# A change to a kernel

A Trainium2 kernel in raw Bass. Each change is traced through the code before it is run; then its result is given, and at the end why.

## The inputs

From the reference program:

~~~python
D_MODEL = 1024
BATCH = 1
SEQ = 256
DEPTH = 1
N_MIXERS = 2
ATT_HEADS = 8
ATT_HEAD_DIM = D_MODEL // ATT_HEADS
MOBA_BLOCK = 256
MOBA_TOPK = 3
MOBA_QUERY_CHUNK = 32
MLSTM_HEADS = 8
MLSTM_DV = D_MODEL // MLSTM_HEADS
MLSTM_DQK = MLSTM_DV // 2
MLSTM_CHUNK = 64
GATE_SOFTCAP = 15.0
D_FF = 4 * D_MODEL
RMS_EPS = 1e-6
N_ATTN_LAYERS = (DEPTH + N_MIXERS - 1) // N_MIXERS
N_MLSTM_LAYERS = DEPTH // N_MIXERS
DEPTH_2 = 2
CHUNK = 64
Q_BLOCK = 128
HEAD_DIM = 64
CONV_WIDTH = D_MODEL // 2
LRU_WIDTH = D_MODEL // 2
CONV_GROUPS = CONV_WIDTH // HEAD_DIM
LRU_HEADS = LRU_WIDTH // HEAD_DIM
SHORT_CONV_K = 3
LRU_CONV_K = 4
RG_C = 8.0
SB_HEADS = D_MODEL // HEAD_DIM
D_FF_2 = ((8 * D_MODEL // 3 + 255) // 256) * 256
N_MOD = 6
EPS = 1e-6
_drawn_inputs = setup_inputs
def setup_inputs(seed=0):
    out = dict(first_inputs(seed))
    for name, value in second_inputs(seed + 1).items():
        if name != "x":
            out[name + "_2"] = value
    return out
def setup_inputs(seed=0):
    import zlib
    import numpy as np
    out = dict(_drawn_inputs(seed))
    spreads = {}
    factors = {'l0_ada_b_2': 2.716,
     'l0_mix_norm_2': 8.0,
     'l0_conv_b_b_2': 64.0,
     'l0_rg_a_w_2': 3.487,
     'l0_rg_a_b_2': 64.0,
     'l0_rg_x_b_2': 64.0,
     'l0_ffn_norm_2': 64.0,
     'l1_ada_b_2': 4.141,
     'l1_mix_norm_2': 64.0,
     'l1_q_norm_2': 64.0,
     'l1_k_norm_2': 64.0,
     'l1_ffn_norm_2': 64.0,
     'l1_w_qkv_2': 2.669,
     'l1_w_out_2': 2.672}
    for name, (base, spread) in spreads.items():
        noise = np.random.default_rng([zlib.crc32(name.encode()), seed]).standard_normal(out[name].shape)
        drawn = base * np.exp(spread * noise) if base else spread * noise
        out[name] = __import__('jax').numpy.asarray(drawn.astype(out[name].dtype))
    for name, factor in factors.items():
        out[name] = (out[name] * factor).astype(out[name].dtype)
    return out
~~~

## The kernel

This version passes the check below. Parts that the changes do not touch are left out, as marked.

~~~python
from contextlib import ExitStack
import concourse.bass as bass
from concourse import mybir
F32 = mybir.dt.float32
F32R = mybir.dt.float32r
ALU = mybir.AluOpType
ACT = mybir.ActivationFunctionType
AX = mybir.AxisListType
P = 128
TOK = 256
NT = TOK // P
D = 1024
KB = D // P
CH = 512
HALF = 256
UNIT = 2048
# ... lines 17 to 20 left out
HEADS = 8
# ... lines 22 to 30 left out
NJ_MLP = F_MLP // CH
NJ_SG = F_SG // 256
SC = P + TOK
U_QKV1 = 0
U_WO1 = U_QKV1 + 12
U_MLP = U_WO1 + 4
U_WIN = U_MLP + 4 * NJ_MLP
U_WOUT0 = U_WIN + 10
U_SG0 = U_WOUT0 + 4
U_QKV2 = U_SG0 + 3 * NJ_SG
U_WOUT1 = U_QKV2 + 12
U_SG1 = U_WOUT1 + 4
U_END = U_SG1 + 3 * NJ_SG
R_CONV_A, R_CONV_B, R_CONV_BIAS, R_RG_A, R_RG_X, R_LAMBDA, N_ROWS = 0, 3, 7, 8, 9, 10, 11
def steps(text):
# ... lines 46 to 53 stand in the diff
    P19 W1 S3 M3 D2 H23 C1 G3 L22 A3 P20 W2 S4 M4 D3 H24 C2 E4 G4 L23 A4 P21 W3 S5 V0 V1 M5 D4 H25 C3 G5 L24 A5 O0
    P22 W4 S6 V2 V3 M6 D5 H26 C4 G6 L25 A6 O1 P23 W5 S7 E5 M7 D6 H27 C5 G7 L26 A7 D7 P24 W6 H28 L27 C6
    P25 W7 L28 V4 V5 C7 O2 H29 L29 P26 V6 V7 O3 H30 L30 P27 H31 L31 P28 H32 P29 H33 P30""")
LRU_STEPS = steps("""B6 U0 H2 L2 U1 H3 E0 L3 M6 U2 H4 T0 L4 C0 B7 U3 H5 E1 L5 U4 H6 G0 L6 M7 U5 H7 G1 D0 E2
    L7 U6 H8 L8 D1 U7 H9 L9 Q0 E3 P0 U8 H10 Y0 L10 R0 J0 U9 H11 E4 L11 K0 U10 H12 Z0 L12 Z1
    U11 H13 L13 I0 U12 H14 U13""")
QKV_CHUNKS = (0, 2, 1, 3, 4, 5)
WIN_CHUNKS = (4, 3, 1, 2, 0)
OUT_LO_FIRST = ((0, 0), (1, 0), (0, 1), (1, 1))
# ... lines 63 to 65 left out
def block_program(nc, a, out):
    ctx = ExitStack()
    with ctx:
# ... lines 69 to 78 left out
        mod = sb("mod", [P, 6 * D])
# ... lines 80 to 83 left out
        aT_hi, aT_lo = aT[:, 0, :, :], aT[:, 1, :, :]
        hT_hi = sb("hT_hi", [P, 4, TOK], F32R)
        hT_lo = sb("hT_lo", [P, 4, TOK], F32R)
# ... lines 87 to 148 left out
        acc = ps("acc", [P, 4, CH])
        ub = ps("ub", [P, 2, CH])
        tp = ps("tp", [P, 2, CH])
# ... lines 152 to 157 left out
        def chunk_banks(ct):
            c = ct - T0["qkv2"]
            return tp[:, :, :] if c < 0 else acc[:, 2 * (c % 2):2 * (c % 2) + 2, :]
        def pair_out(p):
            bank = acc[:, p // 2, :] if p < 4 else ub[:, p // 2 - 2, :]
            return bank[:, (p % 2) * TOK:(p % 2 + 1) * TOK]
        def out_pairs(n):
            b = slice(2 * n, 2 * n + 2)
            if n < 2:
# ... lines 167 to 180 stand in the diff
            return apart[v][0] if v in apart else w_hi[:, v % SLOTS, :]
        def rest_part(v):
            return apart[v][1] if v in apart else w_lo[:, v % SLOTS, :]
        def ada_of(j, t):
            return 3 * (j % 2) + t
        def blocks_in(banks):
# ... lines 187 to 198 stand in the diff
        x_loaded = [sem("x_loaded0"), sem("x_loaded1")]
        rows_loaded = sem("rows_loaded")
# ... lines 201 to 205 left out
        hi_done = sem("hi_done")
        lo_done = sem("lo_done")
        w_used = sem("w_used")
# ... lines 209 to 214 left out
        mix_used = sem("mix_used")
# ... lines 216 to 219 left out
        ada_sum = sem("ada_sum")
        ada_out = sem("ada_out")
        pool_sum = sem("pool_sum")
# ... lines 223 to 231 left out
        sq_done = sem("sq_done")
        sq_half = sem("sq_half")
        var_done = sem("var_done")
        x_half = sem("x_half")
        norm_scaled = sem("norm_scaled")
        rstd_done = sem("rstd_done")
        xn_done = sem("xn_done")
        nT_done = sem("nT_done")
        n_hi = sem("n_hi")
        n_lo = sem("n_lo")
        x_ready = sem("x_ready")
# ... lines 243 to 253 left out
        s_ready = sem("s_ready")
# ... lines 255 to 257 left out
        pT_ready = sem("pT_ready")
        pT_copied = sem("pT_copied")
        o_ready = sem("o_ready")
        o_hi = sem("o_hi")
        o_lo = sem("o_lo")
# ... lines 263 to 283 left out
        post_scaled = sem("post_scaled")
# ... lines 285 to 320 left out
        def parts_to(u, i=None, per=0):
            return plus(2 * u, i, 2 * per)
        def hi_count(v, i=None, per=0):
            return plus(v + 1, i, 2 * per)
        block = ctx.enter_context(nc.Block())
        @block.sync
        def _(sp):
# ... lines 328 to 353 left out
            def load_ada(slot, rb, cols_of, before=None, i=None, per=0):
                if before is not None:
                    sp.wait_ge(ada_used, plus(before, i, per))
                layer, third = cols_of
                src = ada_w[layer][:, bass.ds(rb, 1), third * UNIT:(third + 1) * UNIT]
                sp.dma_start(ada_slot[slot].unsqueeze(1), src).then_inc(ada_loaded[slot], 16)
# ... lines 360 to 363 left out
            def load_gain(n):
                sp.dma_start(gain[:, n % 4, :], gains[n].partition_broadcast(P)).then_inc(gain_loaded[n], 16)
            def load_x(t):
                sp.dma_start(x[:, t, :], a["x"][0, t * P:(t + 1) * P, :]).then_inc(x_loaded[t], 16)
# ... lines 368 to 380 left out
            for dst, src in vectors:
                sp.dma_start(dst, src).then_inc(rows_loaded, 16)
# ... lines 383 to 386 left out
            sp.wait_ge(consts, 2)
# ... lines 388 to 391 left out
            for c in range(2, 6):
                for h in range(2):
# ... lines 394 to 398 left out
                    if c == 2 and h == 0:
                        sp.wait_ge(nT_done, 4)
                    for n in ((0, 1), (2, 3), (4,), (5,), (6, 7), (8,), (9, 10), (11,))[2 * (c - 2) + h]:
                        load_mix(n)
                for dst, src in small[4 * (c - 2):4 * (c - 1)]:
                    sp.dma_start(dst, src).then_inc(small_loaded, 16)
# ... lines 405 to 407 left out
            for n, (c, h) in enumerate(OUT_LO_FIRST):
                proj_half(U_WO1 + n, wo1, c * CH, h)
                for m in ((12, 13), (14,), (15,), ())[n]:
                    load_mix(m)
# ... lines 412 to 423 stand in the diff
                if j > 1:
                    load_ada(ada_of(j, 1), plus(j, i, 2), (0, 2), 3 * j - 4, i, 6)
                down(u + 3, down1, plus(4 * j - 2, i, 8), i, 8)
                if j > 1:
                    load_ada(ada_of(j, 2), plus(j - 2, i, 2), (1, 0), 3 * j - 4, i, 6)
# ... lines 429 to 434 left out
            sp.wait_ge(xn_done, 8)
# ... lines 436 to 443 left out
            sp.wait_ge(x_ready, 4)
            load_gain(7)
            def swiglu(layer):
# ... lines 447 to 457 left out
                if layer == 0:
                    sp.wait_ge(x_ready, 6)
# ... lines 460 to 477 left out
        def _(pool):
# ... lines 479 to 488 left out
            n_rstd = [0]
            n_half = [0]
            def half_var(t, h):
                n_half[0] += 1
                n_rstd[0] += 1
                pool.wait_ge(sq_half, n_half[0])
                pool.tensor_scalar(var[:, t:t + 1], half_sums[:, 2 * t + h:2 * t + h + 1], EPS, None,
                                   ALU.add).then_inc(var_done, 1)
            def rstd_halves():
                for t in range(NT):
                    n_half[0] += 1
                    n_rstd[0] += 1
                    pool.wait_ge(sq_half, n_half[0])
                    chained(pool.tensor_scalar(var[:, t:t + 1], half_sums[:, 2 * t:2 * t + 1], EPS, None, ALU.add))
                    pool.wait_ge(sq_done, n_rstd[0])
                    chained(pool.tensor_tensor(var[:, t:t + 1], half_sums[:, 2 * t + 1:2 * t + 2], var[:, t:t + 1], ALU.add))
                    pool.tensor_tensor(rstd[:, t:t + 1], var[:, t:t + 1], half[:, 0:1], ALU.pow).then_inc(rstd_done, 1)
            def partition_sums(src, dst, done, count, step):
                for n in range(src.shape[-1] // CH):
                    pool.wait_ge(done, count + step * n)
                    pool.partition_all_reduce(dst[:, n * CH:(n + 1) * CH], src[:, n * CH:(n + 1) * CH], P,
                                              bass.bass_isa.ReduceOp.add).then_inc(pool_sum, 1)
# ... lines 511 to 525 left out
            for lo, n, q0 in ((0, P, 0), (P, TOK, P)):
                part = neg_dist[:, lo:lo + n]
                pool.affine_select(out=part, in_=part, compare_op=ALU.is_ge, fill=NEG, base=q0,
# ... lines 529 to 531 left out
                    start_sums(0, n)
            pool.wait_ge(o_ready, HEADS)
# ... lines 534 to 542 stand in the diff
            half_var(1, 0)
            pool.wait_ge(ada_used, 22)
            partition_sums(G_F, G_F, w_used, parts_to(U_WIN + 5), 2)
            rstd_halves()
            pool.wait_ge(xn_done, 16)
# ... lines 548 to 554 stand in the diff
            rstd_halves()
            pool.wait_ge(ada_gain_done, 3)
# ... lines 557 to 567 left out
        def _(act):
# ... lines 569 to 578 left out
            def split_part(v, i=None, per=0):
                act.wait_ge(w_loaded[v % SLOTS], plus(16 * (v // SLOTS + 1), i, 16 * 2 * per // SLOTS))
                if v in held:
                    home_free(v)
                elif v in before_in_slot:
                    act.wait_ge(w_used, before_in_slot[v] + 1)
                elif v >= SLOTS:
# ... lines 586 to 592 stand in the diff
                elif held[v] < 2:
                    act.wait_ge(z_ready, HEADS)
                else:
                    act.wait_ge(wT_ready if held[v] == 3 else so_ready, HEADS)
            n_sq = [0]
            def row_square(t, src):
                n_sq[0] += 1
                act.activation(squares[:, t, :], src, ACT.Square, accum_out=sums[:, t:t + 1]).then_inc(sq_done, 1)
            def half_rstd(t, h, first):
                n_sq[0] += 1
                act.wait_ge(sq_done, n_sq[0])
                act.wait_ge(var_done, first)
                chained(act.activation(log_var[:, t:t + 1], half_sums[:, 2 * t + h:2 * t + h + 1], ACT.Ln,
                                       bias=var[:, t:t + 1]))
                act.activation(rstd[:, t:t + 1], log_var[:, t:t + 1], ACT.Exp, scale=-0.5).then_inc(rstd_done, 1)
            def half_square(t, h, src, done):
                act.activation(squares[:, t, h * CH:(h + 1) * CH], src, ACT.Square, scale=D ** -0.5,
                               accum_out=half_sums[:, 2 * t + h:2 * t + h + 1]).then_inc(done, 1)
            n_norm = [0]
            def norm(u):
# ... lines 613 to 625 left out
                norm_hi(k, 1)
            def norm_hi(k, t, groups=(0, 1)):
                for g in groups:
                    act.wait_ge(nT_done, 4 * k + 2 * t + g + 1)
                    act.activation(aT_hi[:, 4 * g:4 * g + 4, t * P:(t + 1) * P],
# ... lines 631 to 637 stand in the diff
                if ct >= 2:
                    act.wait_ge(cT1, ct - 1)
                act.activation(tokbuf[:, ct % 2, 0, :], bank, ACT.Copy).then_inc(chunk_a, 1)
            def copy_features(u, bank, dst, b):
                act.wait_ge(w_used, parts_to(u + 2))
# ... lines 643 to 647 left out
            def copy_v(u, n):
                act.wait_ge(w_used, parts_to(u + 2))
                act.activation(vtok[:, 0, n * CH:(n + 1) * CH], acc[:, 2 * n, :], ACT.Copy).then_inc(v_a, 1)
            act.dma_start(gain[0:1, 0, :], gains[0].rearrange("(a n) -> a n", a=1)).then_inc(gain_loaded[0], 16)
            def first_norm(u):
# ... lines 653 to 655 left out
                for t in range(NT):
                    act.wait_ge(x_loaded[t], 16)
                    row_square(t, x[:, t, :])
                    act.wait_ge(sq_done, n_sq[0])
                    chained(act.activation(log_var[:, t:t + 1], sums[:, t:t + 1], ACT.Ln, scale=1.0 / D, bias=eps[:, 0:1]))
                    act.activation(rstd[:, t:t + 1], log_var[:, t:t + 1], ACT.Exp, scale=-0.5).then_inc(rstd_done, 1)
# ... lines 662 to 670 left out
            for step, n in ATT_STEPS:
                if step == "H":
                    split_hi(U_QKV1 + n)
                elif step == "X":
# ... lines 675 to 677 left out
                    act.activation(silu_c[:, :], ub[:, 0, 64:64 + KB], ACT.Silu).then_inc(cols_done, 1)
# ... lines 679 to 696 left out
                elif step == "W":
                    act.wait_ge(pT_ready, n + 1)
                    act.activation(probT[:, n, :], tp[:, n % 2, 0:SC], ACT.Copy).then_inc(pT_copied, 1)
                elif step == "V":
                    act.wait_ge(o_ready, n + 1)
                    act.activation(aT_hi[:, n, :], o_bank[n][:, 0:TOK], ACT.Copy).then_inc(o_hi, 1)
            def mlp_norm(u):
                n_norm[0] += 1
                act.wait_ge(tile0_first, 1)
                half_square(0, 0, acc[:, 0, :], sq_half)
# ... lines 707 to 735 stand in the diff
                split_hi(u + 3)
                act.wait_ge(h_T, 1)
                act.activation(hT_hi[:, :, :].rearrange("p (a b) n -> p a b n", a=2), blocks_in(acc[:, 0:2, :]),
                               ACT.Copy).then_inc(hT_hi_done, 1)
            def mlp_slice(u, j, i=None):
                split_hi(u + 2, i, 8)
                act.wait_ge(w_used, parts_to(u + 1, i, 8))
                act.wait_ge(h_ready, plus(j, i, 2))
                act.activation(gbuf[:, 0:2, :], ub[:, :, TOK:], ACT.Copy).then_inc(m_rest, 1)
                split_hi(u + 3, i, 8)
                act.wait_ge(w_used, parts_to(u + 2, i, 8))
                act.activation(gbuf[:, 2:4, :], tp[:, :, TOK:], ACT.Copy).then_inc(m_rest, 1)
# ... lines 748 to 760 left out
                act.wait_ge(w_used, parts_to(u + 4, i, 8))
                act.activation(hT_hi[:, :, :], hbuf, ACT.Copy).then_inc(hT_hi_done, 1)
# ... lines 763 to 770 left out
            def win_norm(u):
# ... lines 772 to 775 left out
                half_square(0, 1, acc[:, 1, :], sq_done)
                half_rstd(0, 1, 5)
                act.wait_ge(x_half, 3)
                half_square(0, 0, x[:, 0, 0:CH], sq_half)
                act.wait_ge(x_ready, 3)
                half_square(0, 1, x[:, 0, CH:D], sq_done)
# ... lines 782 to 788 stand in the diff
                split_part(2 * u + 2)
                split_part(2 * u + 3)
                act.wait_ge(x_half, 4)
                half_square(1, 0, x[:, 1, 0:CH], sq_half)
                act.wait_ge(x_ready, 4)
                half_square(1, 1, x[:, 1, CH:D], sq_done)
# ... lines 795 to 799 left out
            for step, n in LRU_STEPS:
                if step == "H":
                    split_hi(U_WIN + n)
                elif step == "B":
                    if n == 6:
                        act.wait_ge(ada_used, 22)
                        act.dma_start(ada_slot[0], ada_w[1][:, n, 0:UNIT]).then_inc(ada_loaded[0], 16)
                    else:
                        act.wait_ge(cT1, T0["win"] + 1)
                        act.dma_start(ada_last, ada_w[1][:, n, 0:UNIT]).then_inc(ada_loaded[2], 16)
                elif step == "E" and n == 1:
                    act.wait_ge(w_used, parts_to(U_WIN + 4))
# ... lines 812 to 817 left out
                elif step == "E":
                    act.wait_ge(w_used, parts_to(U_WIN + 2 * n + 2))
                    b = 4 * WIN_CHUNKS[n]
                    banks = ub[:, :, :] if n == 4 else acc[:, 2 * (n % 2):2 * (n % 2) + 2, :]
# ... lines 822 to 946 left out
        def _(dve):
# ... lines 948 to 957 left out
            def split_part(v, i=None, per=0):
                dve.wait_ge(hi_done, hi_count(v, i, per))
                dve.tensor_tensor(rest_part(v), w_raw[:, v % SLOTS, :], rounded_part(v).bitcast(F32),
                                  ALU.subtract).then_inc(lo_done, 1)
# ... lines 962 to 966 left out
            n_norm, n_rstd = [0], [0]
            def norm_scale(t, g):
                chained(dve.tensor_tensor(xn[:, t, :], x[:, t, :], g, ALU.mult))
            def norm_rows(t, g, shift):
                n_rstd[0] += 1
                dve.wait_ge(rstd_done, n_rstd[0])
                src, op, by = (x[:, t, :], ALU.mult, g) if shift is None else (xn[:, t, :], ALU.add, shift)
                for g in range(2):
                    c = slice(g * CH, (g + 1) * CH)
                    dve.scalar_tensor_tensor(xn[:, t, c], src[:, c], rstd[:, t:t + 1], by[:, c], ALU.mult,
                                             op).then_inc(xn_done, 1)
            def norm_lo(t, q):
                k = n_norm[0]
                n_norm[0] += t * q
                dve.wait_ge(n_hi, 4 * k + 2 * t + q + 1)
                part = (slice(None), slice(4 * q, 4 * q + 4), slice(t * P, (t + 1) * P))
                bank_lo(aT_lo[part], aT_hi[part], norm_banks(k, t)[q].rearrange("p (b n) -> p b n", n=P)).then_inc(n_lo, 1)
            half = slice(0, CH), slice(CH, D)
            def scaled(t, h, g):
                c = half[h]
                return dve.tensor_tensor(xn[:, t, c], acc[:, 2 * t + h, :], g[:, c], ALU.mult)
            def added(t, h):
                c = half[h]
                return dve.scalar_tensor_tensor(x[:, t, c], xn[:, t, c], rstd[:, t:t + 1], x[:, t, c], ALU.mult, ALU.add)
            def gained(t, h, g):
# ... lines 992 to 1030 stand in the diff
                    gained(t, 0, g)
                    dve.wait_ge(x_ready, 3 + t)
                    gained(t, 1, g).then_inc(norm_scaled, 1)
                dve.wait_ge(sq_half, 5)
                scaled(0, 0, g_post)
                dve.wait_ge(sq_done, n_rstd[0] + 1)
                scaled(0, 1, g_post).then_inc(post_scaled, 1)
                residual(0)
                dve.wait_ge(half_done, 2)
                scaled(1, 0, g_post).then_inc(post_scaled, 1)
                dve.wait_ge(norm_scaled, 1)
                norm_rows(0, g, shift)
                dve.wait_ge(sq_half, 7)
                scaled(1, 1, g_post).then_inc(post_scaled, 1)
# ... lines 1045 to 1055 left out
            def gate(t, g, n=None):
                part = columns(n)
                chained(dve.tensor_tensor(xn[:, t, part], acc_tile(t)[:, part], g[:, part], ALU.mult))
            def add_gated(t, n=None):
                part = columns(n)
# ... lines 1061 to 1064 left out
            def gated_out(n, u_end, g_mod):
# ... lines 1066 to 1068 left out
                gated(0, g_mod, 0).then_inc(x_ready, 1)
                dve.wait_ge(tile0_done, n + 1)
                gated(0, g_mod, 1).then_inc(x_ready, 1)
                dve.wait_ge(half_done, n + 1)
                gated(1, g_mod, 0).then_inc(x_ready, 1)
                dve.wait_ge(last_half, 1)
                for c, done, count in ((2, quarter_done, 1), (3, w_used, parts_to(u_end))):
                    part = slice(c * TOK, (c + 1) * TOK)
# ... lines 1077 to 1101 left out
            def ada(slot, loads, third, col, before, i=None, per=0, step=0, src=None, dst=None):
# ... lines 1103 to 1105 left out
                part = mod[:, third * UNIT:(third + 1) * UNIT] if dst is None else dst
                dve.scalar_tensor_tensor(part, ada_slot[slot] if src is None else src, silu_c[:, bass.ds(col, 1)], part,
                                         ALU.mult, ALU.add).then_inc(ada_used, 1)
            def ada_mix(n):
# ... lines 1110 to 1115 left out
                part = mod[:, n % 2 * D:(n % 2 + 1) * D]
                dve.scalar_tensor_tensor(part, mix_slot[n % 6], silu_c[:, n // 2:n // 2 + 1], part,
                                         ALU.mult, ALU.add).then_inc(mix_used, 1)
            def ada_gain(layer, c, done, count):
                dve.wait_ge(done, count)
                g = 4 + 2 * layer + (c == 4)
                dve.wait_ge(gain_loaded[g], 16)
                part = mod[:, c * D:(c + 1) * D]
                dve.scalar_tensor_tensor(part, part, 1.0, gain[:, g % 4, :], ALU.add, ALU.mult).then_inc(ada_gain_done, 1)
# ... lines 1125 to 1226 left out
            def mlp_first(u):
# ... lines 1228 to 1232 left out
                bank_lo(hT_lo[:, :, :].rearrange("p (a b) n -> p a b n", a=2),
                        hT_hi[:, :, :].rearrange("p (a b) n -> p a b n", a=2), blocks_in(acc[:, 0:2, :])).then_inc(hT_lo_done, 1)
                ada_third(0, 0)
            def mlp_sum(j, h, i=None):
                part = gbuf[:, 2 * h:2 * h + 2, :]
                dve.wait_ge(m_rest, plus(2 * j + h - 1, i, 4))
                dve.tensor_tensor(part, part, (ub, tp)[h][:, :, 0:TOK], ALU.add).then_inc(m_sum, 1)
            def mlp_second(u):
# ... lines 1241 to 1250 left out
                bank_lo(hT_lo[:, :, :], hT_hi[:, :, :], hbuf).then_inc(hT_lo_done, 1)
                ada_third(1, 1)
            def mlp_slice(u, j, i=None):
# ... lines 1254 to 1271 left out
                bank_lo(hT_lo[:, :, :], hT_hi[:, :, :], hbuf).then_inc(hT_lo_done, 1)
            mlp_first(U_MLP)
            mlp_second(U_MLP + 2)
            dve.wait_ge(ada_bias, 16 * 4)
            with dve.Fori(0, (NJ_MLP - 4) // 2) as i:
                for q in range(2):
                    mlp_slice(U_MLP + 6 + 4 * q, 2 + q, i)
# ... lines 1279 to 1285 stand in the diff
            win_norm(U_WIN, gain[:, 3, :], G_M, SH_M)
            def conv_last(dst, src, row, width, bias):
# ... lines 1288 to 1300 left out
            for step, n in LRU_STEPS:
                if step == "L":
                    split_lo(U_WIN + n)
                elif step == "E" and n == 0:
                    copy_chunk(U_WIN, acc[:, 1, :], T0["win"])
                elif step == "T":
                    copy_T(uT, T0["win"], 4 * WIN_CHUNKS[n])
                elif step == "M" and n == 6:
                    ada(0, 5, 0, n, 22, dst=mod_next)
# ... lines 1310 to 1316 stand in the diff
                elif step == "D" and n == 0:
                    dve.wait_ge(lru_i, 1)
# ... lines 1319 to 1357 left out
            def swiglu(layer):
                u, j0, g0 = SG_U[layer], H0[layer], S0[layer]
                def hidden_lo(j, i=None):
                    dve.wait_ge(hT_hi_done, plus(j0 + j + 1, i, 2))
                    b = hT_blocks(j)
                    bank_lo(hT_lo[:, b, :], hT_hi[:, b, :], sg_h).then_inc(hT_lo_done, 1)
                def first():
                    split_lo(u + 2)
                    dve.wait_ge(act_h, j0 + 1)
                    dve.tensor_tensor(sg_h, sg_silu, tp[:, :, TOK:], ALU.mult).then_inc(h_ready, 1)
# ... lines 1368 to 1370 left out
                    bank_lo(hT_lo[:, b, :], hT_hi[:, b, :], blocks_in(acc[:, 0:1, :])[:, 0]).then_inc(hT_lo_done, 1)
                def one(v, j, i=None, third=None):
# ... lines 1373 to 1380 left out
                    dve.tensor_tensor(sg_gate, sg_gate, ub[:, :, 0:TOK], ALU.add).then_inc(g_sum, 1)
# ... lines 1382 to 1389 left out
                    dve.tensor_tensor(sg_up, sg_up, tp[:, :, 0:TOK], ALU.add).then_inc(u_sum, 1)
# ... lines 1391 to 1401 left out
                for third in range(2):
# ... lines 1403 to 1405 left out
                        dve.wait_ge(ada_bias_last, 16)
                    with dve.Fori(0, (NJ_SG - 3) // 4) as i:
# ... lines 1408 to 1414 stand in the diff
            gated_norm(3, (half_done, 3), (half_done, 4), U_QKV2, gate_ffn, G_M, SH_M)
            dve.wait_ge(small_loaded, 16 * 8)
# ... lines 1417 to 1442 left out
            for step, n in STICK_STEPS:
# ... lines 1444 to 1456 left out
                elif step == "A":
                    stick_left_of(n)
# ... lines 1459 to 1465 stand in the diff
                    bank_lo(lo, hi, bank).then_inc(so_lo, 1)
# ... lines 1467 to 1473 stand in the diff
            def part_ready(v, i=None, per=0):
                pe.wait_ge(lo_done, plus(v + 1, i, 2 * per))
            def project_tile(v, t, k, outp, op_hi, op_lo, start, stop):
                wh, wl, q = rounded_part(v), rest_part(v), slice(t * P, (t + 1) * P)
# ... lines 1478 to 1605 left out
                        last.then_inc(half_done, 1)
            n_norm = [0]
# ... lines 1608 to 1614 stand in the diff
                                            ident[:, :])
                    last.then_inc(nT_done, 1)
            def project_T(u, h, banks, i=None, per=0):
                for q in range(2):
                    v = 2 * u + q
                    part_ready(v, i, per)
# ... lines 1621 to 1642 left out
            def entry(u, banks, behind_T0, before_T1, tile1_out=0):
                k = n_norm[0]
                n_norm[0] += 1
                def products(t, p, op, w, begin=False, end=False):
                    part = w(2 * u + p)
                    for n in range(2):
                        last = pe.matmul(banks[t], op[:, 2 * p + n, t * P:(t + 1) * P], part[:, n * CH:(n + 1) * CH],
                                         start=begin and n == 0, stop=end and n == 1)
                    return last
                norm_T(k, 0)
                behind_T0()
                for t in range(NT):
                    hi, lo = rounded_part, rest_part
                    if t == 1 and tile1_out:
                        pe.wait_ge(ada_out, tile1_out)
                    for p, w in ((0, hi), (1, hi), (0, lo), (1, lo), (2, hi), (3, hi)):
                        pe.wait_ge(n_hi, 4 * k + 2 * t + 1 + p // 2)
                        if t == 0 and w is hi:
                            pe.wait_ge(hi_done, hi_count(2 * u + p))
                        elif t == 0:
                            part_ready(2 * u + p)
                        products(t, p, aT_hi, w, p == 0 and w is hi)
                    if t == 0:
                        for p in range(4):
                            if p == 2:
                                before_T1()
                                norm_T(k, 1)
                            pe.wait_ge(n_lo, 4 * k + 1 + p // 2)
                            products(0, p, aT_lo, rounded_part)
                    else:
                        pe.wait_ge(n_lo, 4 * k + 3)
                        for p in range(2):
                            products(1, p, aT_lo, rounded_part).then_inc(w_used, 1)
                pe.wait_ge(n_lo, 4 * k + 4)
                for p in range(2, 4):
                    part_ready(2 * u + p)
                    products(0, p, aT_hi, rest_part, end=p == 3)
                    products(1, p, aT_hi, rest_part)
                    products(1, p, aT_lo, rounded_part, end=p == 3).then_inc(w_used, 1)
            def entry_rests_last(u, banks, gated=False):
# ... lines 1683 to 1686 left out
                def products(t, p, op, w, begin=False, end=False):
                    part, blocks = w(2 * u + p), 4 if gated else 2
                    width = HALF if gated else CH
                    out = banks[t][:, HALF * (p // 2):HALF * (p // 2 + 1)] if gated else banks[t]
                    for n in range(blocks):
                        b = 4 * (p % 2) + n if gated else 2 * p + n
                        last = pe.matmul(out, op[:, b, t * P:(t + 1) * P], part[:, n * width:(n + 1) * width],
                                         start=begin and n == 0, stop=end and n == blocks - 1)
                    return last
# ... lines 1696 to 1708 left out
                for pair in ((0, 1), (2, 3)):
# ... lines 1710 to 1712 left out
                    for p in pair:
                        part_ready(2 * u + p)
                        products(0, p, aT_hi, rest_part, end=p == 3)
                        products(1, p, aT_hi, rest_part, end=p == 3).then_inc(w_used, 1)
            def first_entry(u, banks):
                n_norm[0] += 1
                def products(t, p, op, w, begin=False, end=False):
                    part = w(2 * u + p)
                    for n in range(2):
                        last = pe.matmul(banks[t], op[:, 2 * p + n, t * P:(t + 1) * P], part[:, n * CH:(n + 1) * CH],
                                         start=begin and n == 0, stop=end and n == 1)
                    return last
                norm_T(0, 0)
                for p in range(2):
                    pe.wait_ge(n_hi, 1)
                    pe.wait_ge(hi_done, hi_count(2 * u + p))
# ... lines 1729 to 1731 left out
                pe.wait_ge(n_lo, 1)
# ... lines 1733 to 1737 left out
                pe.wait_ge(n_hi, 2)
                pe.wait_ge(hi_done, hi_count(2 * u + 2))
                products(0, 2, aT_hi, rounded_part)
                pe.wait_ge(n_hi, 3)
# ... lines 1742 to 1744 left out
                pe.wait_ge(n_lo, 2)
                products(0, 2, aT_lo, rounded_part)
                pe.wait_ge(n_lo, 3)
                for p in range(2):
                    products(1, p, aT_lo, rounded_part).then_inc(w_used, 1)
                pe.wait_ge(n_hi, 4)
# ... lines 1751 to 1754 left out
                pe.wait_ge(n_lo, 4)
                products(1, 2, aT_lo, rounded_part).then_inc(w_used, 1)
                pe.wait_ge(hi_done, hi_count(2 * u + 3))
                for t in range(NT):
                    products(t, 3, aT_hi, rounded_part)
                    products(t, 3, aT_lo, rounded_part)
                part_ready(2 * u + 3)
# ... lines 1762 to 1769 stand in the diff
                    for t in range(NT):
                        q = (b % 2) * TOK + t * P
# ... lines 1772 to 1777 left out
            def out_last(u, order, lo_count=0, ahead=False):
# ... lines 1779 to 1782 left out
                if ahead:
# ... lines 1784 to 1789 left out
                    pe.wait_ge(*ahead)
# ... lines 1791 to 1857 left out
            for step, n in ATT_STEPS:
# ... lines 1859 to 1867 left out
                elif step == "U" and n >= 12:
                    pe.wait_ge(o_lo, 8 if n >= 14 else 4)
# ... lines 1870 to 1876 stand in the diff
                        pe.transpose(ub[:, 0, 16 * b:16 * b + N_ROWS], rows[:, b * P:(b + 1) * P], ident[0:N_ROWS, 0:N_ROWS])
                    pe.transpose(ub[:, 0, 64:64 + KB], c_rows[:, :], ident[0:KB, 0:KB]).then_inc(cols_T, 1)
# ... lines 1879 to 1883 left out
                elif step == "S":
                    if n == 0:
                        pe.wait_ge(cols_done, 2)
                    pe.wait_ge(cT_a, C0["qkv1"] + (4 if n >= HEADS // 2 else 2))
                    pe.wait_ge(cT_v, C0["qkv1"] + (4 if n >= HEADS // 2 else 2))
                    if n >= 2:
                        pe.wait_ge(s_max, n - 1)
                    scores(n, qkT[:, n, :], qkT[:, HEADS + n, :]).then_inc(s_ready, 1)
                elif step == "W":
# ... lines 1893 to 1897 left out
                    weights_T(n, prob[:, n % 4, :]).then_inc(pT_ready, 1)
                    weights = n + 1
                elif step == "V":
                    pe.wait_ge(v_a, 2)
                    pe.wait_ge(v_v, 2)
                    pe.wait_ge(pT_copied, HEADS if n >= 6 else n + 1)
                    if n >= 4:
                        pe.wait_ge(s_max, HEADS)
                    f = slice(n * DH, (n + 1) * DH)
                    weighted(o_bank[n][:, 0:TOK], probT[:, n, :], vtok[:, 0, f], vtok[:, 1, f]).then_inc(o_ready, 1)
            ub_banks = ub[:, 0, :], ub[:, 1, :]
            tp_banks = tp[:, 0, :], tp[:, 1, :]
            def ada_sums(n0, n1):
                for n in range(n0, n1):
# ... lines 1912 to 1921 stand in the diff
                    pe.wait_ge(m_sum, plus(2 * j - 3, i, 4))
                project_T_wide(u, ub_banks, i, 8)
# ... lines 1924 to 1937 left out
                mlp_slice(j)
            pe.wait_ge(hT_lo_done, NJ_MLP)
# ... lines 1940 to 1953 stand in the diff
                    if c == 3:
                        pe.wait_ge(lru_gelu, 1)
                    if c == 4:
                        pe.wait_ge(lru_i, 1)
                    project_T(U_WIN + n, n % 2, ub_banks if c == 4 else [acc[:, 2 * (c % 2) + p, :] for p in range(2)])
# ... lines 1959 to 2090 left out
~~~

## The check

Each version is built for the chip and then run in the instruction-level simulator with its race detector on. The run must end, and the outputs must be finite and agree with the reference within bounds. A version can fail by a data race, a semaphore race, a deadlock, NaN or inf, wrong values, a read of memory that it has not written, or a refusal by the build. The simulator fills memory that was never written with NaN and refuses most reads of bytes that still belong to an earlier tile.

## Change 1, to the kernel above

~~~diff
--- before.py
+++ after.py
@@ -46,8 +46,8 @@
     return [(s[0], int(s[1:])) for s in text.split()]
 ATT_STEPS = steps("""L1 U0 H2 L2 U1 H3 E0 L3 U2 H4 T0 L4 U3 H5 L5 E1 X0 G0 G1 U4 H6 L6 Y0 U5 H7 E2 S0 L7 G2 G3 G4 U6 H8 A0 S1 L8
     U7 H9 E3 L9 W0 A1 S2 U8 H10 W1 G5 L10 A2 S3 G6 U9 H11 E4 W2 L11 A3 S4 G7 U10 H12 W3 G8 L12 A4 S5 G9
-    U11 E5 A5 W4 S6 V0 V1 V2 V3 S7 W5 H13 L13 A6 A7 G10 G11 U12 W6 W7 V4 V5 V6 V7 H14 L14 G12 U13 H15 J30 G13 J31 G14
-    G15 U14 H16 L16 U15""")
+    U11 E5 A5 W4 S6 V0 V1 V2 V3 S7 W5 H13 L13 A6 A7 G10 G11 U12 W6 W7 V4 V5 V6 V7 H14 L14 G12 U13 H15 J30 J31 G13 G14
+    G15 U14 H16 U15""")
 STICK_STEPS = steps("""H4 L4 H5 L5 Q0 R0 N0 H6 L6 H7 L7 P4 H8 L8 P5 T0 B0 H9 L9 P6 H10 L10 P7 Q1 R1 N1 H11 L11 P8 H12 L12
     P9 T1 B1 H13 L13 P10 H14 L14 P11 Q2 R2 N2 H15 L15 P12 H16 L16 P13 T2 B2 H17 L17 P14 H18 L18 P15 K0 Q3 R3 N3 H19
     P16 S0 M0 L19 G0 H20 A0 P17 T3 S1 M1 H21 D0 L20 G1 A1 P18 W0 S2 M2 D1 B3 H22 C0 G2 L21 A2
@@ -167,14 +167,13 @@
                 return acc[:, n, :].rearrange("p (b n) -> p b n", n=TOK), hT_hi[:, b, :], hT_lo[:, b, :]
             return ub[:, n - 2, :].rearrange("p (b n) -> p b n", n=TOK), aT_hi[:, b, :], aT_lo[:, b, :]
         def sum_bank(m):
-            return (tp[:, 1, :] if m < 4 else acc[:, 1, :], ub[:, 0, :], ub[:, 1, :], acc[:, 2, :])[m % 4]
+            return (acc[:, 1, :], ub[:, 0, :], ub[:, 1, :], acc[:, 2, :])[m % 4]
         def flat(h):
             return h.rearrange("p b n -> p (b n)")
-        apart = {2 * u + 1: tuple(flat(part) for part in pair) for u, pair in (
-            (U_WO1 + 2, (hT_hi[:, :, :], hT_lo[:, :, :])),
-            (U_WIN - 2, (aT_hi[:, 4:KB, :], aT_lo[:, 4:KB, :])))}
-        held = {2 * u + n: homes[n] for u, homes in ((U_WOUT0 + 2, (3, 2, 1, 0)), (U_QKV2 - 2, (3, 2, 0, 1)),
-                                                     (U_WOUT1 + 2, (0, 1, 3, 2))) for n in range(4)}
+        apart = {2 * (U_WIN - 2) + 1: (flat(aT_hi[:, 4:KB, :]), flat(aT_lo[:, 4:KB, :]))}
+        held = {2 * u + n: homes[n] for u, homes in ((U_WO1 + 2, (0, 1, 3, 2)), (U_WOUT0 + 2, (3, 2, 1, 0)),
+                                                     (U_QKV2 - 2, (3, 2, 0, 1)), (U_WOUT1 + 2, (0, 1, 3, 2)))
+                for n in range(4)}
         apart.update({v: (hold[:, 2 * n, :], hold[:, 2 * n + 1, :]) for v, n in held.items()})
         before_in_slot = {v + SLOTS: v - SLOTS for v in apart}
         def rounded_part(v):
@@ -187,12 +186,10 @@
             return banks.rearrange("p a (b n) -> p a b n", n=TOK)
         def blocks_of(banks):
             return banks.rearrange("p a (b n) -> p b a n", n=TOK)
-        NORMS_T = 3, 5
+        NORMS_T = 1, 3, 5
         def norm_banks(k, t):
             if k in NORMS_T:
                 return [acc[:, 2 * t, :], acc[:, 2 * t + 1, :]]
-            if k == 1:
-                return [acc[:, 0, :], acc[:, 1, :]]
             if k == 2:
                 return [tp[:, 0, :], tp[:, 1, :]]
             return [ub[:, 0, :], ub[:, 1, :]] if t else [tp[:, 0, :], tp[:, 1, :]]
@@ -412,12 +409,15 @@
             proj(U_MLP, up1, 0)
             sp.wait_ge(o_ready, HEADS)
             sp.wait_ge(mix_used, 16)
-            for j in range(2):
-                for t in range(2):
-                    load_ada(ada_of(j, t), j, (0, 1 + t))
+            for t in range(2):
+                load_ada(ada_of(0, t), 0, (0, 1 + t))
             def mlp_slice(j, i=None):
                 u = U_MLP + 4 * j - 2
                 proj_T(u, up1, plus(j * CH, i, 2 * CH), i, 8)
+                if j == 1:
+                    sp.wait_ge(w_used, parts_to(U_MLP))
+                    for t in range(2):
+                        load_ada(ada_of(1, t), 1, (0, 1 + t))
                 if j > 1:
                     load_ada(ada_of(j, 0), plus(j, i, 2), (0, 1), 3 * j - 4, i, 6)
                 down(u + 2, down1, plus(4 * j - 4, i, 8), i, 8)
@@ -534,9 +534,11 @@
             pool.wait_ge(mix_used, 11)
             start_sums(1, 0, mod_next)
             half_var(0, 0)
-            half_var(1, 0)
             half_var(0, 0)
             half_var(1, 0)
+            half_var(1, 0)
+            pool.wait_ge(mix_used, 16)
+            partition_sums(mod[:, 0:UNIT], mod[:, 0:UNIT], w_used, parts_to(U_MLP + 12), 8)
             half_var(0, 0)
             half_var(0, 0)
             half_var(1, 1)
@@ -548,7 +550,7 @@
             start_sums(1, 1)
             partition_sums(GATE_F, gate_ffn, ada_used, 24, 0)
             partition_sums(mod_next[:, 0:D], mod[:, 0:D], ada_used, 24, 0)
-            pool.wait_ge(pool_sum, 4)
+            pool.wait_ge(pool_sum, 8)
             start_sums(1, 2, done=ada_bias_last)
             partition_sums(mod_next[:, D:UNIT], mod[:, D:UNIT], w_used, parts_to(U_SG0 + 12), 12)
             partition_sums(mod[:, UNIT:2 * UNIT], mod[:, UNIT:2 * UNIT], ada_used, 32, 2)
@@ -586,7 +588,12 @@
                     act.wait_ge(w_used, plus(v - SLOTS + 1, i, 2 * per))
                 act.activation(rounded_part(v), w_raw[:, v % SLOTS, :], ACT.Copy).then_inc(hi_done, 1)
             def home_free(v):
-                if v < U_SG0 * 2:
+                if v < U_MLP * 2:
+                    if held[v] < 2:
+                        act.wait_ge(s_ready, HEADS)
+                    else:
+                        act.wait_ge(pT_ready if held[v] == 3 else o_ready, HEADS)
+                elif v < U_SG0 * 2:
                     act.wait_ge(lru_ya if held[v] == 0 else lru_yb, 1)
                 elif v < U_QKV2 * 2:
                     act.wait_ge(w_used, parts_to(U_SG0))
@@ -631,7 +638,7 @@
                                    norm_banks(k, t)[g].rearrange("p (b n) -> p b n", n=P), ACT.Copy).then_inc(n_hi, 1)
             def ada_parts(n0, n1):
                 for n in range(n0, n1):
-                    act.wait_ge(ada_sum, n + 1)
+                    act.wait_ge(ada_sum, n - 3)
                     act.activation(mod[:, n * CH:(n + 1) * CH], sum_bank(n), ACT.Copy).then_inc(ada_out, 1)
             def copy_chunk(u, bank, ct):
                 act.wait_ge(w_used, parts_to(u + 2))
@@ -707,29 +714,28 @@
                 act.wait_ge(tile0_done, 1)
                 half_square(0, 1, acc[:, 1, :], sq_done)
                 half_rstd(0, 1, 1)
-                act.wait_ge(w_used, parts_to(u - 1))
-                half_square(1, 0, acc[:, 2, :], sq_half)
+                split_part(2 * u + 2)
                 act.wait_ge(x_half, 1)
                 half_square(0, 0, x[:, 0, 0:CH], sq_half)
                 act.wait_ge(x_ready, 1)
                 half_square(0, 1, x[:, 0, CH:D], sq_done)
-                half_rstd(0, 1, 3)
+                half_rstd(0, 1, 2)
                 act.wait_ge(post_scaled, 2)
+                half_square(1, 0, acc[:, 2, :], sq_half)
+                act.wait_ge(w_used, parts_to(u))
                 half_square(1, 1, acc[:, 3, :], sq_done)
-                half_rstd(1, 1, 2)
-                norm_hi(1, 0)
-                split_part(2 * u + 2)
-                split_part(2 * u + 3)
+                norm_hi(1, 0, (0,))
+                half_rstd(1, 1, 3)
+                norm_hi(1, 0, (1,))
                 act.wait_ge(x_half, 2)
                 half_square(1, 0, x[:, 1, 0:CH], sq_half)
                 act.wait_ge(x_ready, 2)
                 half_square(1, 1, x[:, 1, CH:D], sq_done)
                 half_rstd(1, 1, 4)
-                ada_parts(0, 2)
+                split_part(2 * u + 3)
                 norm_hi(1, 1)
             mlp_norm(U_MLP)
             def mlp_first(u):
-                ada_parts(2, 4)
                 split_hi(u + 2)
                 act.wait_ge(w_used, parts_to(u + 2))
                 act.activation(gtok, tp[:, :, :], ACT.Relu).then_inc(act_h, 1)
@@ -782,7 +788,7 @@
                 half_rstd(0, 1, 6)
                 act.wait_ge(w_used, parts_to(u))
                 half_square(1, 1, acc[:, 3, :], sq_half)
-                act.wait_ge(post_scaled, 4)
+                act.wait_ge(post_scaled, 5)
                 half_square(1, 0, acc[:, 2, :], sq_done)
                 half_rstd(1, 0, 7)
                 norm_hi(2, 0)
@@ -992,39 +998,39 @@
                 c = half[h]
                 return dve.tensor_tensor(xn[:, t, c], x[:, t, c], g[:, c], ALU.mult)
             def mlp_norm(u, g_post, g):
+                def residual(t):
+                    n_rstd[0] += 1
+                    dve.wait_ge(rstd_done, n_rstd[0])
+                    dve.wait_ge(post_scaled, 1 + 2 * t)
+                    added(t, 0).then_inc(x_half, 1)
+                    added(t, 1).then_inc(x_ready, 1)
                 dve.wait_ge(sq_half, 1)
                 scaled(0, 0, g_post)
                 dve.wait_ge(sq_done, n_rstd[0] + 1)
                 scaled(0, 1, g_post).then_inc(post_scaled, 1)
-                n_rstd[0] += 1
-                dve.wait_ge(rstd_done, n_rstd[0])
-                dve.wait_ge(post_scaled, 1)
-                added(0, 0).then_inc(x_half, 1)
-                added(0, 1).then_inc(x_ready, 1)
-                dve.wait_ge(sq_half, 2)
-                scaled(1, 0, g_post)
-                dve.wait_ge(w_used, parts_to(u))
-                scaled(1, 1, g_post).then_inc(post_scaled, 1)
+                residual(0)
+                dve.wait_ge(w_used, parts_to(u - 1))
+                scaled(1, 0, g_post).then_inc(post_scaled, 1)
+                split_part(2 * u)
                 dve.wait_ge(x_ready, 1)
                 norm_rows(0, g, None)
-                n_rstd[0] += 1
-                dve.wait_ge(rstd_done, n_rstd[0])
-                dve.wait_ge(post_scaled, 2)
-                added(1, 0).then_inc(x_half, 1)
-                added(1, 1).then_inc(x_ready, 1)
+                dve.wait_ge(sq_done, n_rstd[0] + 1)
+                scaled(1, 1, g_post).then_inc(post_scaled, 1)
+                residual(1)
                 norm_lo(0, 0)
                 norm_lo(0, 1)
-                split_part(2 * u + 2)
                 dve.wait_ge(x_ready, 2)
                 norm_rows(1, g, None)
-                split_part(2 * u + 3)
+                split_part(2 * u + 1)
                 norm_lo(1, 0)
                 norm_lo(1, 1)
+                split_part(2 * u + 2)
+                split_part(2 * u + 3)
             def win_norm(u, g_post, g, shift):
                 def residual(t):
                     n_rstd[0] += 1
                     dve.wait_ge(rstd_done, n_rstd[0])
-                    dve.wait_ge(post_scaled, 3 + 2 * t)
+                    dve.wait_ge(post_scaled, 4 + 2 * t)
                     added(t, 0).then_inc(x_half, 1)
                     added(t, 1).then_inc(x_ready, 1)
                     dve.wait_ge(x_half, 3 + t)
@@ -1279,7 +1285,7 @@
             for j in range(NJ_MLP - 2, NJ_MLP):
                 mlp_slice(U_MLP + 4 * j - 2, j)
             split_part(2 * U_WIN)
-            ada_gain(0, 1, ada_out, 4)
+            ada_gain(0, 1, pool_sum, 4)
             split_part(2 * U_WIN + 1)
             dve.wait_ge(gain_loaded[3], 16)
             dve.wait_ge(ada_gain_done, 1)
@@ -1310,7 +1316,7 @@
                 elif step == "M":
                     ada(2, 4, 0, n, 23, src=ada_last, dst=mod_next)
                 elif step == "I":
-                    ada_gain(0, 4, pool_sum, 2)
+                    ada_gain(0, 4, pool_sum, 6)
                 elif step == "P":
                     dve.wait_ge(lru_u, 2)
                     dve.tensor_tensor(uT[:, 4:8, :], uT[:, 4:8, :], uT[:, 8:12, :], ALU.mult).then_inc(lru_p, 1)
@@ -1408,7 +1414,7 @@
                         for q in range(2):
                             one(u + 5 + 3 * q + 12 * third, 2 + q + 4 * third, i, third if layer == 0 else None)
                 if layer == 0:
-                    ada_gain(1, 1, pool_sum, 8)
+                    ada_gain(1, 1, pool_sum, 12)
                 one(u + 3 * NJ_SG - 4, NJ_SG - 1)
             swiglu(0)
             dve.wait_ge(ada_gain_done, 3)
@@ -1459,7 +1465,7 @@
                 elif step == "D":
                     stick_weights(n)
                 elif step == "K":
-                    ada_gain(1, 4, pool_sum, 14)
+                    ada_gain(1, 4, pool_sum, 18)
                 elif step == "O":
                     dve.wait_ge(so_hi, n + 1)
                     bank, hi, lo = out_pairs(n)
@@ -1467,7 +1473,7 @@
             dve.wait_ge(ada_gain_done, 4)
             gated_norm(4, (tile0_first, 3), (w_used, parts_to(U_SG1 - 1)), U_SG1, GATE_M, G_F, SH_F)
             swiglu(1)
-            dve.wait_ge(pool_sum, 16)
+            dve.wait_ge(pool_sum, 20)
             gated_out(5, U_END, GATE_F)
         @block.tensor
         def _(pe):
@@ -1608,7 +1614,7 @@
             def norm_T(k, t):
                 for g, bank in enumerate(norm_banks(k, t)):
                     pe.wait_ge(xn_done, 4 * k + 2 * t + g + 1)
-                    if k in (1, 2) and t == 1:
+                    if k == 2 and t == 1:
                         pe.wait_ge(n_lo, 4 * k + g + 1)
                     for b in range(4):
                         last = pe.transpose(bank[:, b * P:(b + 1) * P], xn[:, t, (4 * g + b) * P:(4 * g + b + 1) * P],
@@ -1762,8 +1768,46 @@
                 for t in range(NT):
                     last = products(t, 3, aT_hi, rest_part, end=True)
                 last.then_inc(w_used, 1)
-            def no_sums():
-                return None
+            def mlp_entry(u, banks):
+                k = n_norm[0]
+                n_norm[0] += 1
+                def products(t, p, op, w, begin=False, end=False):
+                    part = w(2 * u + p)
+                    for n in range(2):
+                        last = pe.matmul(banks[t], op[:, 2 * p + n, t * P:(t + 1) * P], part[:, n * CH:(n + 1) * CH],
+                                         start=begin and n == 0, stop=end and n == 1)
+                    return last
+                norm_T(k, 0)
+                for p in range(3):
+                    pe.wait_ge(n_hi, 4 * k + 1 + p // 2)
+                    pe.wait_ge(hi_done, hi_count(2 * u + p))
+                    products(0, p, aT_hi, rounded_part, begin=p == 0)
+                part_ready(2 * u)
+                products(0, 0, aT_hi, rest_part)
+                for p in range(3):
+                    pe.wait_ge(n_lo, 4 * k + 1 + p // 2)
+                    products(0, p, aT_lo, rounded_part)
+                norm_T(k, 1)
+                pe.wait_ge(hi_done, hi_count(2 * u + 3))
+                products(0, 3, aT_hi, rounded_part)
+                products(0, 3, aT_lo, rounded_part)
+                for p in range(4):
+                    pe.wait_ge(n_hi, 4 * k + 3 + p // 2)
+                    products(1, p, aT_hi, rounded_part, begin=p == 0)
+                products(1, 0, aT_hi, rest_part)
+                pe.wait_ge(n_lo, 4 * k + 3)
+                products(1, 0, aT_lo, rounded_part).then_inc(w_used, 1)
+                products(1, 1, aT_lo, rounded_part)
+                part_ready(2 * u + 1)
+                products(0, 1, aT_hi, rest_part)
+                products(1, 1, aT_hi, rest_part).then_inc(w_used, 1)
+                pe.wait_ge(n_lo, 4 * k + 4)
+                for p in (2, 3):
+                    products(1, p, aT_lo, rounded_part)
+                for p in (2, 3):
+                    part_ready(2 * u + p)
+                    products(0, p, aT_hi, rest_part, end=p == 3)
+                    products(1, p, aT_hi, rest_part, end=p == 3).then_inc(w_used, 1)
             def hidden_T(h, out):
                 n = h.shape[-1] // P
                 for b in range(n):
@@ -1870,7 +1914,7 @@
                     if n < 14:
                         out_unit(U_WO1, OUT_LO_FIRST, n - 12)
                     elif n == 14:
-                        out_last(U_WO1, OUT_LO_FIRST)
+                        out_last(U_WO1, OUT_LO_FIRST, ahead=(o_lo, 8))
                 elif step == "X":
                     pe.wait_ge(rows_loaded, 16 * 7)
                     for b in range(LB):
@@ -1912,10 +1956,7 @@
                     pe.matmul(sum_bank(n), ones[:, :], mod[:, n * CH:(n + 1) * CH], start=True,
                               stop=True).then_inc(ada_sum, 1)
             pe.wait_ge(consts, 2)
-            pe.wait_ge(mix_used, 16)
-            ada_sums(0, 2)
-            entry(U_MLP, tp_banks, lambda: ada_sums(2, 3), lambda: ada_sums(3, 4), tile1_out=1)
-            pe.wait_ge(ada_out, 4)
+            mlp_entry(U_MLP, tp_banks)
             def mlp_slice(j, i=None):
                 u = U_MLP + 4 * j - 2
                 if j > 1:
@@ -1940,14 +1981,14 @@
             down(U_WIN - 2, 0, operand=last_h, left=(1,))
             down(U_WIN - 1, 1, final=True, operand=last_h, left=(1,))
             pe.wait_ge(ada_used, 22)
-            pe.wait_ge(post_scaled, 3)
+            pe.wait_ge(post_scaled, 4)
             ada_sums(4, 6)
-            entry(U_WIN, (acc[:, 0, :], acc[:, 1, :]), lambda: ada_sums(6, 7), lambda: ada_sums(7, 8), tile1_out=5)
+            entry(U_WIN, (acc[:, 0, :], acc[:, 1, :]), lambda: ada_sums(6, 7), lambda: ada_sums(7, 8), tile1_out=1)
             for step, n in LRU_STEPS:
                 if step == "U" and 1 < n < 10:
                     c = n // 2
                     if n == 2:
-                        pe.wait_ge(ada_out, 8)
+                        pe.wait_ge(ada_out, 4)
                     if c == 2:
                         pe.wait_ge(cT_a, C0["win"] + 1)
                         pe.wait_ge(cT_v, C0["win"] + 1)
~~~

### Trace

1. Hunks in order.
- ATT_STEPS: J31 moves before G13, and L16 goes.
- sum_bank: the tp bank is dropped. apart/held: parts 28..31 move to hold homes 0,1,3,2.
- norm_banks: norm 1 uses acc[2t], acc[2t+1].
- SP: ada slots 3,4 load after w_used 32.
- Pool: half_var order, four in-place sums of mod[:,0:UNIT], and pool_sum 4 to 8.
- ACT: a home_free branch, ada_parts counts, mlp_norm reordered, post_scaled 5.
- DVE: mlp_norm reordered, win_norm 4+2t, pool_sum 4/6/12/18/20.
- PE: norm_T guard only for k=2, new mlp_entry, out_last ahead, ada sums 0..3 removed, ada_out 1/4.

2. Part numbering. U_WO1=12 and U_MLP=16, so the held parts are 28..31 and MLP entry takes 32..35. ACT still does H16 (hi 32,33), then `split_part(2 * u + 2)` and `(2 * u + 3)`, so hi_done runs 33,34,35,36. DVE does J30, J31, then 2u, 2u+1, 2u+2, 2u+3, so lo_done stays in part order. Removing L16 leaves no hole.

3. Slots. Does part 32 overwrite a rounded part still in use? before_in_slot maps v+SLOTS to v-SLOTS for every held v, because 28..31 no longer occupy w_hi or w_lo. The wait `before_in_slot[v] + 1` covers the last tenant of that slot.

4. Homes. ACT waits s_ready 8 for homes 0,1, pT_ready 8 for home 3 and o_ready 8 for home 2. H14 and H15 come after S7, W7 and V7 in the steps, and PE issues all of those before U13, so no cycle forms. The declaration of hold and its aliases is left out. The pattern equals that of U_WOUT1 (z_ready, wT_ready, so_ready).

5. mlp_norm variances. ACT signals sq_half for (0,0), (0,0), (1,0), (1,0); Pool's new list is the same. Could the second half_var(0,0) overwrite var[:,0] while Ln reads it? ACT issues the second square after the chained Ln, and Pool waits sq_half 2. half_sums[:,0] is rewritten only after var_done 1. half_rstd waits var_done 1,2,3,4, matching.

6. sq_done and rstd_done. first_norm leaves 2 in each. Squares (0,1), (0,1), (1,1), (1,1) give sq_done 3..6. DVE waits sq_done 3, rstd 3 (residual 0), rstd 4 (norm_rows 0), sq_done 5, rstd 5, rstd 6. rstd[:,0] is rewritten only after x_ready 1, and rstd[:,1] after x_ready 2.

7. PSUM reads by two engines. acc[0]: DVE after sq_half 1. acc[1]: DVE after sq_done 3. acc[2]: DVE first at w_used 30, then ACT after `post_scaled, 2`. acc[3]: ACT at w_used 32, then DVE after sq_done 5. No bank is read by both at once. Whether w_used 30 means acc[2] is final rests on out_last's left-out body in ahead mode; the printed gated_norm(4) uses `(w_used, parts_to(U_SG1 - 1))` in the same role.

8. post_scaled. mlp_norm now gives 1,2,3; residual waits 1 and 3. win_norm gives 4,5,6: residual waits 4 and 6, ACT waits 5 before acc[2], and PE waits 4 before acc[1]. Each of the win_norm and PE values equals the old value plus one, which is the increment added.

9. Norm transposes. norm_T(1,0) writes acc[0], acc[1] after xn_done 5,6, past every reader. norm_T(1,1) writes acc[2], acc[3] after xn_done 7,8; norm_rows(1) waits rstd_done 6, later than the ACT squares and the DVE scaling. The dropped n_lo guard protected shared banks, and tile 1 now has its own.

10. Deadlock walk in mlp_entry.
- PE transposes tile 0. ACT norm_hi group 0 needs nT_done 5, which DVE's norm_rows(0) allowed.
- ACT then posts rstd 5, group 1, squares and rstd 6.
- DVE: residual(1), norm_lo(0,*) on n_hi 5,6, norm_rows(1).
- PE's part_ready(32) is met by split_part(2u), which sits before norm_rows(0). norm_T(1,1) waits xn_done 7, which depends on none of PE's later work.
- ACT splits 35 before norm_hi(1,1); PE's hi_done wait for 35 follows norm_T(1,1).
- DVE splits 33 before norm_lo(1,*), then 34 and 35. PE asks in the order 33, n_lo 8, 34, 35.
The chain ends.

11. Products. Tile 0: hi p0..3, lo p0..3, rest p0..3. Tile 1: the same twelve. Start comes only at p=0 on hi, stop at rest p=3. tp[0] and tp[1] are separate banks, so one group's clearing cannot touch the other. The four w_used increments each follow the last use of parts 32, 33, 34, 35: part 33's lo products for both tiles precede `products(1, 1, aT_hi, rest_part)`.

12. Pool sums. mod[:,0:UNIT] is complete at mix_used 16. The waits w_used 56, 64, 72, 80 lie below 2*U_WIN=96 (taking F_MLP as D_FF=4096), so Pool passes them before the MLP ends and before win_norm needs half_var. Does DVE read the sums early? `ada_gain(0, 1, pool_sum, 4)` covers shift and gain columns alike.

13. pool_sum later. 4 sums, G_F 6, gate_ffn 8, mod_next[0:D] 10, mod_next[D:] 12. The waits 6, 8, 12 match; 18 and 20 are the old 14 and 16 plus four.

14. PE ada sums. Only n=4..7 remain, so ada_sum is 1..4 and ACT waits n-3. tile1_out=1 protects acc[1], where sum 4 sits, and the later wait is ada_out 4. The removed waits mix_used 16 and ada_out 4 guarded only the sums that are gone.

15. SP. Slots 0,1 still load after o_ready and mix_used 16. Slots 3,4 load after proj_T for unit 18 and w_used 32, by when the held weights of WO1 are consumed. PE reaches 32 without those slots. proj_T needs at most lo_done of parts up to 35, which DVE finishes in mlp_norm. No cycle. Whether slots 0,1 share bytes with hold is in left-out lines.

16. out_last with ahead=(o_lo, 8): PE has already waited o_lo 8 at n >= 14, so that wait adds nothing. J31 before G13 needs the load of unit 15, whose preceding load_mix(15) reuses the slot of mix 9; G9 is earlier on DVE.

17. Weighing: every printed count, bank handover and new PE order closes. The riskiest new access is ACT writing parts 28..31 into the attention buffers under hold, closed on the printed side by the s_ready, pT_ready and o_ready waits at HEADS. A left-out alias there, with nothing ordering the two accesses, would show as a data race. The forecast is a pass.

Verdict before the run: it passes the check (chance of passing: 79 in 100).

### Result

The version passed the check. It also gave the right result on a Trainium2 chip.

## Why change 1 passed

A near version failed with a data race:

~~~text
PsumBankConflict: PSUM bank conflict (core 0): Activation READ(acc) and the earlier DVE READ(acc) both use PSUM bank 2, partitions 0-31, and nothing orders them: the earlier instruction is DVE instruction #153 and engine Activation is only synchronized with DVE instructions through #152.
Prior Instruction I-2916 : DVE TensorTensor wait:S[w_used]>=30 out=[dt.float32@xn_set+1024:[[2048, 128], [1, 512]]] in=[dt.float32@acc_set+1024:[[2048, 128], [1, 512]], dt.float32@gain_set+1024:[[4096, 128], [1, 512]]] op=AluOpType.mult 
[cut]
~~~

From that version to this one:

~~~diff
--- before.py
+++ after.py
@@ -721,5 +721,5 @@
                 half_square(0, 1, x[:, 0, CH:D], sq_done)
                 half_rstd(0, 1, 2)
-                act.wait_ge(w_used, parts_to(u - 1))
+                act.wait_ge(post_scaled, 2)
                 half_square(1, 0, acc[:, 2, :], sq_half)
                 act.wait_ge(w_used, parts_to(u))
@@ -789,5 +789,5 @@
                 act.wait_ge(w_used, parts_to(u))
                 half_square(1, 1, acc[:, 3, :], sq_half)
-                act.wait_ge(post_scaled, 4)
+                act.wait_ge(post_scaled, 5)
                 half_square(1, 0, acc[:, 2, :], sq_done)
                 half_rstd(1, 0, 7)
@@ -1002,5 +1002,5 @@
                     n_rstd[0] += 1
                     dve.wait_ge(rstd_done, n_rstd[0])
-                    dve.wait_ge(post_scaled, t + 1)
+                    dve.wait_ge(post_scaled, 1 + 2 * t)
                     added(t, 0).then_inc(x_half, 1)
                     added(t, 1).then_inc(x_ready, 1)
@@ -1011,9 +1011,9 @@
                 residual(0)
                 dve.wait_ge(w_used, parts_to(u - 1))
-                scaled(1, 0, g_post)
+                scaled(1, 0, g_post).then_inc(post_scaled, 1)
                 split_part(2 * u)
                 dve.wait_ge(x_ready, 1)
                 norm_rows(0, g, None)
-                dve.wait_ge(w_used, parts_to(u))
+                dve.wait_ge(sq_done, n_rstd[0] + 1)
                 scaled(1, 1, g_post).then_inc(post_scaled, 1)
                 residual(1)
@@ -1031,5 +1031,5 @@
                     n_rstd[0] += 1
                     dve.wait_ge(rstd_done, n_rstd[0])
-                    dve.wait_ge(post_scaled, 3 + 2 * t)
+                    dve.wait_ge(post_scaled, 4 + 2 * t)
                     added(t, 0).then_inc(x_half, 1)
                     added(t, 1).then_inc(x_ready, 1)
@@ -1982,5 +1982,5 @@
             down(U_WIN - 1, 1, final=True, operand=last_h, left=(1,))
             pe.wait_ge(ada_used, 22)
-            pe.wait_ge(post_scaled, 3)
+            pe.wait_ge(post_scaled, 4)
             ada_sums(4, 6)
             entry(U_WIN, (acc[:, 0, :], acc[:, 1, :]), lambda: ada_sums(6, 7), lambda: ada_sums(7, 8), tile1_out=1)
~~~

The place most likely to break is bank 2 of `acc`, which ACT and DVE both read in `mlp_norm`. DVE waits `w_used` 30, reads it in `scaled(1, 0, g_post)`, and that instruction raises `post_scaled` to 2. ACT waits `act.wait_ge(post_scaled, 2)` before `half_square(1, 0, acc[:, 2, :], sq_half)`, so its read follows the completed DVE read.

The near version had `act.wait_ge(w_used, parts_to(u - 1))` there, also 30. Both engines were released by the same PE count, and its DVE read raised no semaphore. The message names this pair: DVE TensorTensor with `S[w_used]>=30` on `acc_set+1024` and an Activation read of bank 2.

Bank 3 had the same shape in the near version: both engines waited `parts_to(u)`, 32. The message does not name it; a conflict there is likely, not run. Now ACT reads first and DVE waits `sq_done` 5. `residual` waits 1 and 3, so the added increment cannot release tile 1's residual early.

The rule that decides it is on the Trainium skill's PSUM page: two engines on one bank and quadrant at once collide, reads against reads included. The message applies the same rule. The version also gave the right result on the chip.

The trace in hindsight. The forecast was right. Step 7 decided it: it gave the order of the two readers for each of the four `acc` banks, with `post_scaled` 2 for bank 2 and `sq_done` 5 for bank 3, and these are the orders the near version lacked. Step 8 confirmed the shifted counts 1, 2, 3. Steps 4, 7 and 15 left doubts on unprinted lines: the aliases of `hold`, the body of `out_last` in ahead mode, and the bytes of the ada slots. The passing check showed no fault from any of them, and the chip's result was right.

To carry over. When a reordering lets two engines read one PSUM bank and quadrant, check that one reader is held until the other's read has completed, as here by a wait on a semaphore raised by the other reader's instruction, since a shared wait on the producer's count by itself leaves the two reads unordered.
